# A change to a kernel

A Trainium2 kernel in raw Bass. Each change is traced through the code before it is run; then its result is given, and at the end why.

## The inputs

From the reference program:

~~~python
D_MODEL = 1024
BATCH = 1
SEQ = 1024
DEPTH = 1
N_META = 16
D_CONV = D_MODEL
CONV_WIDTH = 31
HG_HEADS = 8
HG_DK = 128
HG_DV = D_MODEL // HG_HEADS
D_HK = HG_HEADS * HG_DK
D_HV = HG_HEADS * HG_DV
CHUNK = 64
EPS = 1e-6
SPLIT_SIZES = (D_CONV, D_CONV, D_CONV, D_HK, D_HK, D_HV, D_HV, D_MODEL, D_MODEL)
D_IN = D_CONV * 3 + D_HK * 2 + D_HV * 2 + D_MODEL * 2
_first_inputs = first_inputs
_narrow_inputs = first_inputs
LEFT_CHUNKS = 8
BAND = (LEFT_CHUNKS + 1) * CHUNK
ATT_HEAD_DIM = 64
ATT_HEADS = D_MODEL // 128
ATT_WIDTH = ATT_HEADS * ATT_HEAD_DIM
REL_CLIP = 128
CONV_CH = D_MODEL // 4
CONV_K = 3
SG_WIDTH = D_MODEL // 4
SG_GROUPS = 4
SG_GROUP_DIM = SG_WIDTH // SG_GROUPS
SG_BLOCK = 128
GROUP_DIM = 64
MIX_WIDTH = ATT_WIDTH + CONV_CH + SG_WIDTH
N_GROUPS = MIX_WIDTH // GROUP_DIM
IN_WIDTH = 3 * ATT_WIDTH + 3 * CONV_CH + 2 * SG_WIDTH
D_FF = 4 * D_MODEL
_first_inputs_2 = second_inputs
_narrow_inputs_2 = second_inputs
D_MIX = D_MODEL
OFF_Q = 0
def setup_inputs(seed=0):
    out = dict(first_inputs(seed))
    for name, value in second_inputs(seed + 1).items():
        if name != "x":
            out[name + "_2"] = value
    for name, value in third_inputs(seed + 2).items():
        if name != "x":
            out[name + "_3"] = value
    return out
def setup_inputs(seed=0):
    import zlib
    import numpy as np
    out = dict(_drawn_inputs(seed))
    spreads = {}
    factors = {'rel_bias_2': 2.765}
    for name, (base, spread) in spreads.items():
        noise = np.random.default_rng([zlib.crc32(name.encode()), seed]).standard_normal(out[name].shape)
        drawn = base * np.exp(spread * noise) if base else spread * noise
        out[name] = __import__('jax').numpy.asarray(drawn.astype(out[name].dtype))
    for name, factor in factors.items():
        out[name] = (out[name] * factor).astype(out[name].dtype)
    return out
~~~

## The kernel

This version passes the check below. Parts that the changes do not touch are left out, as marked.

~~~python
from contextlib import ExitStack
import numpy as np
import concourse.bass as bass
from concourse import mybir
F = mybir.dt.float32
FR = mybir.dt.float32r
I32 = mybir.dt.int32
ACT = mybir.ActivationFunctionType
ALU = mybir.AluOpType
AX = mybir.AxisListType.X
ADD, SUB, MUL, MAX, MIN = ALU.add, ALU.subtract, ALU.mult, ALU.max, ALU.min
COPY, SQUARE, EXP, SQRT = ACT.Copy, ACT.Square, ACT.Exp, ACT.Sqrt
P = 128
D_MODEL = 1024
T = 1024
KT = 8
META = 16
TM = T + META
TAPS = 31
HIST = TAPS - 1
EPS = 1e-6
# ... lines 22 to 26 left out
BAND = 640
# ... lines 28 to 47 left out
SGU, QKV, SHORT, OUT2, MLP2 = 100, 108, 120, 126, 138
# ... lines 49 to 58 left out
def down_at(base, g, j, hf=0):
# ... lines 60 to 66 left out
POOL_ORDER = (0, 1, 2, 6, 7, 3, 4, 5)
# ... lines 68 to 72 left out
    def tick(self, *key, by=1):
        self.n += by
        assert not self.draft or key not in self.at, key
        self.at[key] = self.n
        return self.sem, by
    def __call__(self, *key):
        return self.sem, (self.at.get(key, 1) if self.draft else self.at[key])
class Transfers:
    def __init__(self, signals):
        self.signals, self.n = signals, 0
    def turn(self):
        s = self.signals[self.n % len(self.signals)]
        self.n += 1
        return s, (s.sem, s.n) if s.n else None
# ... lines 87 to 93 left out
        self.loaded, self.stored = self.loads.done, self.stores.done
        self.hi, self.lo = new("weight_hi"), new("weight_lo")
        self.gemm, self.h_used = new("product_done"), new("tile_used")
        self.h_hi, self.h_lo_v, self.h_lo_p = new("tile_hi"), new("tile_lo_dve"), new("tile_lo_pool")
        self.ev, self.ev_v = new("evacuated_act"), new("evacuated_dve")
        self.sq, self.acc_v, self.acc_p = new("squares"), new("sums_dve"), new("sums_pool")
        self.tok, self.root, self.inv = new("token_sums"), new("token_roots"), new("token_inverses")
        self.bc, self.row, self.nrm = new("rows_spread"), new("rows_kept"), new("normed")
# ... lines 102 to 107 left out
        self.gn_pe, self.gn_act, self.gn_dve = new("group_sums"), new("group_act"), new("group_dve")
        self.at_pe, self.at_act, self.at_dve = new("attention_products"), new("attention_act"), new("attention_dve")
        self.sc_dve = new("short_conv_dve")
# ... lines 111 to 114 left out
class Banks:
    def __init__(self, aps):
        self.aps, self.freed, self.n, self.at = list(aps), [None] * len(aps), 0, {}
    def take(self, key, until):
        s = self.n % len(self.aps)
        self.n += 1
        old, self.freed[s], self.at[key] = self.freed[s], until, self.aps[s]
        return self.aps[s], old
    def of(self, *key):
        return self.at[key]
    def only(self, *aps):
        self.aps, self.freed, self.n = list(aps), [None] * len(aps), 0
class Side:
    def __init__(self):
        self.jobs = []
    def turn(self, n=1):
        for _ in range(n):
            if self.jobs:
                try:
                    next(self.jobs[0])
                except StopIteration:
                    self.jobs.pop(0)
    def add(self, job):
        self.jobs.append(job)
        return job
    def finish(self, job):
        while job in self.jobs:
            self.turn()
# ... lines 143 to 145 left out
def pause(n):
    for _ in range(n):
        yield
# ... lines 149 to 154 left out
def flat(ap):
    return ap.rearrange("p a b -> p (a b)")
# ... lines 157 to 163 left out
def program(nc, A, tables, draft):
# ... lines 165 to 168 left out
    def sb(name, shape, dt=F, scope=ctx):
        return scope.enter_context(nc.sbuf_tensor(name, shape, dt))
# ... lines 171 to 173 left out
    hh = sb("hh", [P, KT, TM], FR)
    hl = sb("hl", [P, KT, TM], FR)
# ... lines 176 to 179 left out
    O = X = MX = Y = B0 = sb("B0", [P, KT, T])
    psum = ctx.enter_context(nc.psum_tensor("psum", [P, 8, 512], F))
# ... lines 182 to 202 left out
    with ExitStack() as s:
        Cb = sb("Cb", [P, KT, T], F, s)
        av = sb("av", [P, 2, HIST + T], F, s)
# ... lines 206 to 211 left out
    with ExitStack() as s:
        qa = sb("qa", [P, 2, T], F, s)
        ka = sb("ka", [P, 2, T], F, s)
        va = sb("va", [P, 2, T], F, s)
        oa = sb("oa", [P, 8, 128], F, s)
        bias = sb("bias", [P, 2, BAND], F, s)
# ... lines 218 to 225 stand in the diff
        sgw = sb("sgw", [P, 4, 128], F, s)
        sgc = sb("sgc", [P, 3, 256], F, s)
# ... lines 228 to 239 left out
    with ExitStack() as s:
# ... lines 241 to 245 left out
        row = sb("row", [4, 2, T], F, s)
# ... lines 247 to 270 left out
    def V(name, i=0, n=1):
        return vec[:, VECS[name][0] + i:VECS[name][0] + i + n]
# ... lines 273 to 275 left out
    ident, ones = C("ident"), C("ones")
    selA8 = C("selA8").rearrange("p (h m) -> p h m", h=8)
    selB8 = C("selB8", 8).rearrange("p (h m) -> p h m", h=8)
# ... lines 279 to 291 stand in the diff
    def spent(i):
        return c.gemm(i, 1 if i in DOWN else 0)
    def free_tile(ver, k):
        last = POOL_ORDER[-1] if ver == "cat" else KT - 1
# ... lines 296 to 298 left out
    def side_of(ap, hf):
        return ap[:, hf * 512:(hf + 1) * 512]
    def on_pool(ver, k):
        return k in GP_TILES and (ver, k) != ("mix", 5)
    def gn_sq(k):
# ... lines 304 to 313 stand in the diff
    def up_buf(tmp6, u):
# ... lines 315 to 328 left out
    def xr_of(m, *hf):
        if not hf:
            return av[:, m % 2, 0:T]
        n = m - 4 + 4 * hf[0]
        return av[:, n // 2 % 2, n % 2 * 512:n % 2 * 512 + 512]
    def square_of(m):
# ... lines 335 to 342 stand in the diff
    CAT_ORDER = (0, 1, 2, 6, 7, 5, 3, 4)
    POOLS = (3, 2, 1, 0)
    def mixed(k):
        return c.at_act("mx", k) if k < 4 else c.gn_dve("y", k - 4, 1)
    def tensor():
        pe = nc.tensor
        side = Side()
        def grab(ring, key, until):
            x, old = ring.take(key, until)
            if old:
                pe.wait_ge(*old)
            return x
        split_in = set()
        def three(pr, hd, i, k, kw, first, final, xh, xl, off, halves=(0, 1)):
            s = i % 2
            if (i, kw // 4) not in split_in:
                split_in.add((i, kw // 4))
                pe.wait_ge(*c.lo(i, kw // 4))
            a, b = wh[:, s, kw * 128:(kw + 1) * 128], wl[:, s, kw * 128:(kw + 1) * 128]
            if hd is not None:
                parts = [(pr[:, j, 0:REST], HEAD + j * REST, REST) for j in range(2)]
                lead = [(hd[:, 0:HEAD], 0, HEAD)]
                groups = [parts, lead] if first else [parts + lead]
            else:
                groups = [[(pr[:, j, :], off + j * 512, 512) for j in halves]]
            for g in groups:
                for n, (w, x) in enumerate(((a, xh), (b, xh), (a, xl))):
                    for out, c0, width in g:
                        ins = pe.matmul(out, w, x[:, k, c0:c0 + width], start=first and n == 0, stop=final and n == 2)
            return ins
        def gemm(i, until, lead=None, ready=None, last=False, order=tuple(range(KT))):
            pr = grab(pairs, (i, 0), until)
            hd = grab(head, (i,), lead) if lead else None
            for n, k in enumerate(order):
                if ready:
                    pe.wait_ge(*low_done(ready, k))
                ins = three(pr, hd, i, k, k, n == 0, n == KT - 1, hh, hl, META)
                if last and n < KT - 1:
                    ins.then_inc(*c.h_used.tick(i, k))
                if n < KT - 1:
                    side.turn()
            ins.then_inc(*c.gemm.tick(i, 0))
            side.turn()
        def gemm_half(i, hf, until, ver=None):
            pr = grab(pairs, (i, 0), until)
            for k in range(KT):
                if ver:
                    pe.wait_ge(*low_done(ver, k, hf))
                ins = three(pr, None, i, k, k, k == 0, k == KT - 1, hh, hl, META, (hf,))
                if k < KT - 1:
# ... lines 393 to 398 stand in the diff
                k = order[n]
                if n == 0:
                    prs[e] = grab(pairs, (i + e, 0), untils[e])
# ... lines 402 to 417 left out
        def spread(st, slot, meta=False):
# ... lines 419 to 524 left out
        job = None
# ... lines 526 to 564 left out
        job = None
# ... lines 566 to 615 left out
        for hf in range(2):
# ... lines 617 to 620 left out
        def group_norm(ks):
# ... lines 622 to 632 left out
            for k in ks:
                for g in range(2):
                    x = grab(aux, ("gb", k, g), c.gn_dve("y", k, g))
                    pe.wait_ge(*c.gn_dve("r", ks[0], g))
                    pe.matmul(x, selB4[:, k, :], R[:, g * 512:(g + 1) * 512],
                              start=True, stop=True).then_inc(*c.gn_pe.tick("row", k, g))
                yield
        def spatial():
# ... lines 641 to 650 left out
            for m in range(2):
                for g in range(2):
                    x = grab(aux, ("mix", m, g), c.sp_dve("add", m, g))
                    pe.wait_ge(*c.sp_dve("b", 7))
                    for b_ in range(4):
                        for n in range(2):
                            ins = pe.matmul(x[64 * n:64 * n + 64, b_ * 128:(b_ + 1) * 128],
                                            vg[:, 4 * g + b_, (2 * m + n) * 64:(2 * m + n + 1) * 64],
                                            sgw[:, 2 * m + n, :], start=True, stop=True)
                    ins.then_inc(*c.sp_pe.tick("mix", m, g))
                    yield
# ... lines 662 to 726 stand in the diff
            for n in range(4):
                until = c.ev("sv", n, hf) if n < 2 else c.ev("su", n - 2, hf)
                gemm_half(SGU + 4 * hf + n, hf, until, "nx2" if n == 0 else None)
            if hf == 0:
# ... lines 731 to 754 stand in the diff
        duo(OUT2, "mix", [c.ev_v("x2", 0), c.ev_v("x2", 1)], order=MIX_ORDER)
# ... lines 756 to 770 left out
        for hf in range(2):
# ... lines 772 to 816 left out
        for hf in range(2):
            last_downs(MLP2, hf, hdh, hdl)
            side.add(rest_square("n6", hf))
        for hf in range(2):
# ... lines 821 to 900 left out
        job = None
# ... lines 902 to 948 left out
        for hf in range(2):
# ... lines 950 to 976 left out
    def scalar():
        se = nc.scalar
        side = Side()
        done = [0]
        def split(n):
            while done[0] <= min(n, NSLAB - 1):
                i = done[0]
                done[0] += 1
                s = i % 2
                se.wait_ge(*c.weight_in[s](i))
                if i >= 2:
                    se.wait_ge(*spent(i - 2))
                se.activation(wh[:, s, :], raw[:, s, :], COPY).then_inc(*c.hi.tick(i))
        def slab(i):
            split(i + 1)
            side.turn(KT)
# ... lines 993 to 1010 left out
        def roots(st, slot, func, meta=False, **kw):
# ... lines 1012 to 1118 left out
        job = None
# ... lines 1120 to 1204 left out
        job = None
# ... lines 1206 to 1275 left out
        def squares_out(m, *hf):
            se.wait_ge(*c.ev_v("out", m, *hf))
            for n, (st, scale) in enumerate((("o1", 1.0), ("o2", V("final_g", m)))):
                dst, x = out_square(m, n), X[:, m, :]
                if m > 3:
                    se.wait_ge(*(c.acc_v(st, 4, *hf) if m == 7 else c.acc_v(st, m - 3)))
                    dst, x = side_of(dst, *hf), side_of(x, *hf)
                se.activation(dst, x, SQUARE, scale=scale).then_inc(*c.sq.tick(st, m, *hf))
        def roots_out(hf):
            ra, rb = (rr[:, z, 4 * hf:4 * hf + 4] for z in range(2))
            se.wait_ge(*c.tok("o", hf))
            se.activation(ra, aux.of("tok", "o", hf)[:, 0:4], SQRT, scale=1.0 / 1024,
                          bias=EPS).then_inc(*c.root.tick("o1", hf))
# ... lines 1289 to 1314 left out
        def group_norm(ks, ready, slot_free, rows_free):
            for n, k in enumerate(ks):
                se.wait_ge(*ready[n])
                se.wait_ge(*slot_free[n])
                se.activation(gn_sq(k), MX[:, 4 + k, :], SQUARE).then_inc(*c.gn_act.tick("sq", k))
                yield
            se.wait_ge(*c.gn_pe("sum", ks[-1]))
            if rows_free:
                se.wait_ge(*rows_free)
            for g in range(2):
                se.activation(group_rows(ks)[:, g * 512:(g + 1) * 512], aux.of("gs", ks[0], g)[0:8, :], SQRT,
                              scale=1.0 / 64, bias=EPS).then_inc(*c.gn_act.tick("root", ks[0], g))
            yield from pause(5 + len(ks))
        def spatial():
            for g in range(2):
                yield from pause(2 if g == 0 else 5)
                for m in range(2):
                    se.wait_ge(*c.sp_pe("t", m, g))
                    se.activation(vg[:, 4 * g:4 * g + 4, 128 * m:128 * (m + 1)], chunks(aux.of("sv", m, g), 4),
                                  COPY).then_inc(*c.sp_act.tick("t", m, g))
# ... lines 1335 to 1337 left out
            se.activation(bag[:, :, 1:2], bag[:, :, 1:2], SQRT, scale=1.0, bias=EPS).then_inc(*c.sp_act.tick("sd"))
            yield
            yield from pause(8 + 8 + 4)
            yield from group_norm([2, 3], [c.sp_dve("mul", 0, 1), c.sp_dve("mul", 1, 1)],
# ... lines 1342 to 1382 stand in the diff
            x = pairs.of(i, 0)[:, hf, :]
            if n < 2:
                se.activation(vg[:, 4 * hf:4 * hf + 4, 128 * m:128 * (m + 1)], chunks(x, 4),
                              ACT.Gelu).then_inc(*c.ev.tick("sv", m, hf))
            else:
                se.wait_ge(*c.stored("xs", 6 + m, hf))
                se.activation(side_of(MX[:, 6 + m, :], hf), x, ACT.Gelu).then_inc(*c.ev.tick("su", m, hf))
# ... lines 1390 to 1395 left out
        job = side.add(spatial())
        for n in range(4):
            slab(SGU + 4 + n)
            gates_in(n, 1)
        for j in range(4):
# ... lines 1401 to 1441 stand in the diff
        high("mix", 7, MX[:, 7, :], mixed(7))
        duo(OUT2)
        side.drain()
        def square(st, m, ready, *hf):
            se.wait_ge(*ready)
            dst, x = square_5(st, m), X[:, m, :]
# ... lines 1448 to 1451 left out
            if hf:
                dst, x = side_of(dst, *hf), side_of(x, *hf)
            se.activation(dst, x, SQUARE).then_inc(*c.sq.tick(st, m, *hf))
        def half_mean_root(st, hf):
            se.wait_ge(*c.tok(st, hf))
            se.activation(rr[:, 0, 4 * hf:4 * hf + 4], aux.of("tok", st, hf)[:, 0:4], SQRT, scale=1.0 / 1024,
                          bias=EPS).then_inc(*c.root.tick(st, hf))
        def mlp_high(k, hf):
            half_high("ff2", k, hf, half_slot(xn, k), c.nrm("ff2", k, hf))
        def relu_half(base, tmp6, u, hf):
            se.wait_ge(*c.gemm(base + 4 * hf + u, 0))
            if 4 * hf + u > 5:
                se.wait_ge(*c.ml_dve("lo", base, u - 2, 0))
            se.activation(up_half(tmp6, u, hf), pairs.of(base + 4 * hf + u, 0)[:, hf, :],
                          ACT.Relu).then_inc(*c.ev.tick("up", base, u, hf))
        def first_ups(base, tmp6, xh, high):
            def up_high(u, hf):
                se.wait_ge(*c.ml_dve("sq", base, u, hf))
# ... lines 1470 to 1530 left out
        for hf, tiles in ((0, ((), (), (), ())), (1, ((), (0, 1), (2, 3, 4), (5, 6)))):
# ... lines 1532 to 1624 left out
        job = side.add(mlstm(0))
# ... lines 1626 to 1752 left out
    def vector():
        ve = nc.vector
        side = Side()
# ... lines 1756 to 1766 left out
        def inverse(st, slot, meta=False):
# ... lines 1768 to 1797 left out
        ve.tensor_tensor(lbv[:, 0, :], lbv[:, 1, :], lbv[:, 2, :], ADD).then_inc(*c.small.tick("sum"))
# ... lines 1799 to 1847 left out
                        ve.tensor_tensor(dst, src, m, MUL).then_inc(*c.hg_dve.tick("A", h, lv, g))
# ... lines 1849 to 1903 left out
        job = None
# ... lines 1905 to 1942 left out
            def add(k):
                ve.wait_ge(*c.sq("cs", k))
                if k > 1:
                    ve.wait_ge(*c.acc_v("cs", k - 1))
                ve.tensor_tensor(accc[:, :], accc[:, :], tmp[:, (23 + k) % 3, :], ADD).then_inc(*c.acc_v.tick("cs", k))
# ... lines 1948 to 1979 left out
        job = None
# ... lines 1981 to 2124 left out
                    ve.scalar_tensor_tensor(y, y, V("gg2", 4 + k), aux.of("gb", k, g), MUL,
                                            MUL).then_inc(*c.gn_dve.tick("y", k, g))
                yield
        def spatial():
# ... lines 2129 to 2137 left out
            ve.reciprocal(bag[:, :, 1:2], bag[:, :, 1:2]).then_inc(*c.sp_dve.tick("inv"))
            yield
            ve.wait_ge(*c.sp_dve("inv"))
            ve.wait_ge(*c.loaded("sgc"))
            for i in range(8):
# ... lines 2143 to 2145 left out
                ve.tensor_tensor(vg[:, i, :], vg[:, i, :], sgc[:, 0, :], MUL).then_inc(*c.sp_dve.tick("g", i))
                ve.wait_ge(*c.sp_dve("g", i))
                ve.tensor_tensor(vg[:, i, :], vg[:, i, :], sgc[:, 1, :], ADD).then_inc(*c.sp_dve.tick("b", i))
                yield
            yield from pause(8)
            for m in range(2):
                for g in range(2):
# ... lines 2153 to 2156 left out
                    ve.tensor_tensor(chunks(u, 4), chunks(aux.of("mix", m, g), 4),
                                     sgc[:, 2:3, m * 128:(m + 1) * 128].to_broadcast([P, 4, 128]),
                                     ADD).then_inc(*c.sp_dve.tick("add", m, g))
                    ve.wait_ge(*c.ev("su", m, g))
                    ve.wait_ge(*c.sp_dve("add", m, g))
# ... lines 2162 to 2211 stand in the diff
                         C("tri").rearrange("p (o t) -> p o t", o=1).to_broadcast([P, 4, 128]),
                         MUL).then_inc(*c.sp_dve.tick("ws"))
        ve.memset(zb[:, 0:2], 0.0).then_inc(*c.sp_dve.tick("pad"))
# ... lines 2215 to 2221 stand in the diff
            yield from group_norm([m])
        for m in range(2):
# ... lines 2224 to 2232 stand in the diff
            for n in (1, 2):
                ve.wait_ge(*c.sc_dve("tap", m, n - 1))
                key = ("tap", m, 1) if n == 1 else ("c", m)
# ... lines 2236 to 2242 stand in the diff
                    low("mix", k, MX[:, k, :])
            ve.wait_ge(*c.ev("bg", m))
            ve.wait_ge(*c.sc_dve("c", m))
            ve.tensor_tensor(y, y, gt[:, 0, :], MUL).then_inc(*c.sc_dve.tick("y", m))
# ... lines 2247 to 2252 left out
        def mixed_in(m, *hf):
            i, x, b = OUT2 + m + (4 * hf[0] if hf else 0), X[:, m, :], xb_of(m)
            ve.wait_ge(*c.gemm(i, 0))
            ve.wait_ge(*c.loaded("xb", m))
# ... lines 2257 to 2260 left out
        def add_mean_square(st, m, *hf):
            acc, y = acc5[:, :], square_5(st, m)
            ve.wait_ge(*c.sq(st, m, *hf))
# ... lines 2264 to 2311 left out
            ve.tensor_tensor(q, q, q, MUL).then_inc(*c.ml_dve.tick("sq", base, u, *hf))
            ve.wait_ge(*c.ml_act("hi", base, u, *hf))
            ve.tensor_tensor(xl, q, fp(xh), SUB).then_inc(*c.ml_dve.tick("lo", base, u, *hf))
# ... lines 2315 to 2344 left out
        for hf, tiles in ((0, {}), (1, {2: (0, 1), 3: (2,), 4: (3, 4), 5: (5,), 6: (6, 7)})):
# ... lines 2346 to 2399 left out
            ve.tensor_scalar(i_, i_, -1.0, None, MUL).then_inc(*c.gt_dve.tick("nm"))
# ... lines 2401 to 2507 left out
        job = None
# ... lines 2509 to 2531 left out
                ve.tensor_tensor(q[:, w:], src[:, w:], src[:, 0:T - w], ADD).then_inc(*c.pl_dve.tick("sum", g, t))
# ... lines 2533 to 2678 left out
            ve.tensor_tensor(x, x, aux.of("row", "m2", hf), SUB).then_inc(*c.nrm.tick("m2", k, hf))
# ... lines 2680 to 2753 left out
        side = Side()
        done = [0]
        def split(n):
            while done[0] <= min(n, NSLAB - 1):
                i = done[0]
                done[0] += 1
                s = i % 2
                gp.wait_ge(*c.hi(i))
                for p in range(2):
                    a = slice(p * 512, (p + 1) * 512)
                    gp.tensor_tensor(wl[:, s, a], raw[:, s, a], fp(wh[:, s, a]), SUB).then_inc(*c.lo.tick(i, p))
        def slab(i):
            split(i + 1)
            side.turn(KT)
# ... lines 2768 to 2822 left out
        job = None
# ... lines 2824 to 2840 left out
        job = None
# ... lines 2842 to 2917 left out
    def sync():
        sp = nc.sync
        side = Side()
# ... lines 2921 to 2928 left out
        def load(key, out, in_):
            s, before = c.loads.turn()
            if before:
                sp.wait_ge(*before)
            sp.dma_start(out, in_).then_inc(*s.tick(*key, by=16))
# ... lines 2934 to 2938 left out
        def slab(i, last=False):
            fetch(i + 2)
            side.turn(KT - 1)
            if last:
                fetch(i + 3)
            side.turn()
# ... lines 2945 to 2989 left out
        def branch(base, name, source, freed):
            load((name, 0), av[:, 0, 0:T], source(0))
            duo(base)
            for m in range(8):
                if m < 7:
                    sp.wait_ge(*freed(m - 1))
# ... lines 2996 to 3014 left out
        for n, (m, hf) in enumerate(tiles):
# ... lines 3016 to 3021 left out
        def keep(*ks):
# ... lines 3023 to 3037 stand in the diff
        load(("sgw",), flat(sgw[:, :, :]), A["sgw"])
        load(("sgc",), flat(sgc[:, :, :]), A["sgc"])
        fetch(SGU + 7)
        keep_half(6, 1)
        keep_half(7, 1)
# ... lines 3043 to 3055 stand in the diff
        sp.wait_ge(*c.stored("xs", 0))
        load(("xb", 0), xs0[:, :], XS[0])
# ... lines 3058 to 3081 left out
        for hf in range(2):
# ... lines 3083 to 3194 left out
    bias = I["rel_bias_2"][0][:, rel]
# ... lines 3196 to 3212 left out
_INS = ("xin", "wts", "vec", "cst", "masks", "bias", "sgw", "sgc", "w_pool")
# ... lines 3214 to 3221 left out
        A = {n: nc.dram_tensor("in_" + n, arrays["in_" + n].shape, F, kind="ExternalInput").ap() for n in _INS}
# ... lines 3223 to 3227 left out
~~~

## The check

Each version is built for the chip and then run in the instruction-level simulator with its race detector on. The run must end, and the outputs must be finite and agree with the reference within bounds. A version can fail by a data race, a semaphore race, a deadlock, NaN or inf, wrong values, a read of memory that it has not written, or a refusal by the build. The simulator fills memory that was never written with NaN and refuses most reads of bytes that still belong to an earlier tile. The race detector takes semaphore waits and drains, with what follows from them, as order. Queue order serves between TensorE's matmuls and transposes, except in the row-tile case below; on another engine it does not order a compute instruction's write after an earlier compute instruction's read, whatever the distance. It also counts as data races, when nothing orders them, two engines on one PSUM bank and 32-partition quadrant, reads included; two matmuls from different row tiles of one tiling mode into one bank and quadrant; and two Pool instructions in which different Q7 cores both read or both write the same 16 partitions, the cores being counted from each operand's start partition. A wait on an engine's compute instruction covers its earlier compute instructions. Most reads of SBUF or PSUM bytes last written under another tensor's name are refused, padding included.

## Change 1, to the kernel above

~~~diff
--- before.py
+++ after.py
@@ -218,8 +218,8 @@
         pp = sb("pp", [P, 3, BAND], F, s)
         pt = sb("pt", [P, 2, BAND], F, s)
         st2 = sb("st2", [P, 4, 8], F, s)
-        ss2 = sb("ss2", [P, 8], F, s)
-        rsum = sb("rsum", [P, 2, 8], F, s)
+        ss2 = sb("ss2", [P, 16], F, s)
+        rsum = sb("rsum", [P, 16], F, s)
         zb = sb("zb", [P, T + 2], F, s)
         gt = sb("gt", [P, 2, T], F, s)
         vg = sb("vg", [P, 8, 256], F, s)
@@ -279,13 +279,15 @@
     selA4 = C("selA4").rearrange("p (t m) -> p t m", t=4)
     selB4 = C("selB4", 8).rearrange("p (t m) -> p t m", t=4)
     pairs = Banks([psum[:, 0:2, :], psum[:, 2:4, :]])
+    lanes = Banks([psum[:, 2, :], psum[:, 3, :]])
     head = Banks([psum[:, 4, :]])
     aux = Banks([psum[:, 5, :], psum[:, 6, :], psum[:, 7, :]])
-    S, TL, PT, OUT = psum[:, 4:6, :], psum[:, 5, 128:256], psum[:, 6, :], psum[:, 7, :]
+    S = [flat(psum[:, 4 * hd:4 * hd + 2, :]) for hd in range(2)]
+    OUT = S[1][:, 640:768]
+    PT = [flat(psum[:, 6:8, :])[:, 0:640], flat(psum[:, 6:8, :])[:, 640:1024], S[0][:, 640:896]]
     LB, OML = lbv[:, 1, :], lbv[:, 2, :]
     i_, f_, a_, u_, w_ = row[:, 0, :], row[:, 1, :], pb[0:4, 0, :], pb[0:4, 1, :], h3[0:4, :]
     shf = kd3[0:4, :]
-    osq = vg[:, :, 0:64]
     decay = work[:, 4, :]
     def lev(lv):
         return work[:, lv % 4, 0:T]
@@ -304,10 +306,12 @@
         return gt[:, 0 if k == 2 else 1, :]
     def group_rows(ks):
         return zb[0:8, 2:] if 2 in ks else qa[0:8, 0, :]
-    def pp_slot(j, n):
-        return pp[:, (16 * j + n) % 3, :]
-    def pt_slot(j, n):
-        return pt[:, (16 * j + n) % 2, :]
+    def pp_slot(n, hd):
+        z = 2 * (n % 2) + hd
+        return pp[:, z, :] if z < 3 else flat(vg[:, :, :])[:, 0:BAND]
+    def pt_slot(n, hd):
+        a = BAND * (1 + hd)
+        return flat(vg[:, :, :])[:, a:a + BAND] if n % 2 else pt[:, hd, :]
     def gate_buf(m):
         return (sg[:, 1, 0:T], sg[:, 1, 0:T], sg[:, 1, 0:T], sg[:, 1, 0:T], av[:, 0, 0:T], av[:, 1, 0:T],
                 sg[:, 1, 0:T], av[:, 0, 0:T])[m]
@@ -335,8 +339,10 @@
         return t7[:, (0, 0, 1, 3, 4, 5, 0, 1)[m], :] if m else acc7[:, :]
     sums = t7[:, 2, :]
     def keys(i):
-        n = min(BAND, 128 * (i % 8 + 1))
-        return n, 128 * (i % 8 + 1) - n
+        n = min(BAND, 128 * (i + 1))
+        return n, 128 * (i + 1) - n
+    def turned(n, hd):
+        return min(384, keys(n)[0]) if hd else keys(n)[0]
     taps = flat(psum[:, 6:8, :])
     KEEP_X = (6, 7, 4, 5, 0, 1, 2, 3)
     MIX_ORDER = (0, 1, 2, 3, 4, 6, 7, 5)
@@ -393,6 +399,15 @@
                     side.turn()
             ins.then_inc(*c.gemm.tick(i, 0))
             side.turn()
+        def gemm_halves(i, untils):
+            for hf in range(2):
+                grab(lanes, (i, hf), untils[hf])
+                for k in range(KT):
+                    ins = three(psum[:, 2:4, :], None, i, k, k, k == 0, k == KT - 1, hh, hl, META, (hf,))
+                    if k < KT - 1:
+                        side.turn()
+                ins.then_inc(*(c.gemm.tick(i, 0) if hf else c.gemm.tick(i, "left")))
+                side.turn()
         def duo(i, ver, untils, lead=None, order=tuple(range(KT))):
             prs, hds = [None, None], [None, None]
             for e, n in duo_steps():
@@ -662,65 +677,66 @@
             yield from group_norm([2, 3])
         def attention(j):
             s = j % 2
-            sp = flat(S)
-            if j:
-                pe.wait_ge(*c.at_act("mx", j - 1))
             pe.wait_ge(*c.ev("av", j))
             for n in range(8):
-                ins = pe.transpose(sp[:, n * 128:(n + 1) * 128], va[:, s, n * 128:(n + 1) * 128], ident)
+                ins = pe.transpose(S[1][:, n * 128:(n + 1) * 128], va[:, s, n * 128:(n + 1) * 128], ident)
             ins.then_inc(*c.at_pe.tick("vT", j))
             yield
-            for n in range(18):
-                if n < 16:
-                    hd, i = n // 8, n % 8
+            for n in range(10):
+                if n < 8:
                     nk, k0 = keys(n)
-                    lo = 64 * hd
                     if n == 0:
                         pe.wait_ge(*c.at_act("vT", j))
+                        if j:
+                            pe.wait_ge(*c.at_act("mx", j - 1))
                     else:
-                        pe.wait_ge(*c.at_dve("max", j, n - 1))
-                    if nk > 512 and n >= 2 and keys(n - 2)[0] > 512:
-                        pe.wait_ge(*c.at_act("tail", j, n - 2))
-                    for a0 in range(0, nk, 512):
-                        wd = min(512, nk - a0)
-                        ins = pe.matmul(sp[:, a0:a0 + wd], qa[lo:lo + 64, s, i * 128:(i + 1) * 128],
-                                        ka[lo:lo + 64, s, k0 + a0:k0 + a0 + wd], start=True, stop=True)
+                        pe.wait_ge(*(c.at_dve("o", j, n - 3) if n > 2 else c.at_dve("max", j, n - 1, 1)))
+                    for a0 in range(0, nk, 256):
+                        wd = min(256, nk - a0)
+                        for hd in range(2):
+                            lo = 64 * hd
+                            ins = pe.matmul(S[hd][:, a0:a0 + wd], qa[lo:lo + 64, s, n * 128:(n + 1) * 128],
+                                            ka[lo:lo + 64, s, k0 + a0:k0 + a0 + wd], start=True, stop=True)
                     ins.then_inc(*c.at_pe.tick("qk", j, n))
-                if n >= 2:
-                    m = n - 2
-                    hd, i = m // 8, m % 8
-                    nk = min(BAND, 128 * (i + 1))
-                    kt = i + 1 - nk // 128
-                    pe.wait_ge(*c.at_act("pT", j, m))
-                    if m == 0 and j:
-                        pe.wait_ge(*c.at_dve("o", j - 1, 1))
-                    if m == 8:
-                        pe.wait_ge(*c.at_dve("o", j, 0))
-                    for b_ in range(nk // 128):
-                        a0 = (kt + b_) * 128 + 64 * hd
-                        ins = pe.matmul(OUT[:, 64 * i:64 * i + 64], pt_slot(j, m)[:, b_ * 128:(b_ + 1) * 128],
-                                        va[:, s, a0:a0 + 64], start=(b_ == 0), stop=(b_ == nk // 128 - 1))
-                    ins.then_inc(*c.at_pe.tick("pv", j, m))
-                if 1 <= n < 17:
+                yield
+                if 1 <= n < 9:
                     m = n - 1
-                    nk = min(BAND, 128 * (m % 8 + 1))
-                    p = pp_slot(j, m)
-                    pe.wait_ge(*c.at_act("exp", j, m))
-                    if nk > 512:
-                        pe.transpose(TL, p[:, 512:640], ident).then_inc(*c.at_pe.tick("tail", j, m))
+                    nk = keys(m)[0]
                     if m:
-                        pe.wait_ge(*c.at_act("pT", j, m - 1))
-                    elif j:
-                        pe.wait_ge(*c.at_act("pT", j - 1, 15))
-                    for b_ in range(min(512, nk) // 128):
-                        ins = pe.transpose(PT[:, b_ * 128:(b_ + 1) * 128], p[:, b_ * 128:(b_ + 1) * 128], ident)
+                        pe.wait_ge(*c.at_act("pT", j, m - 1, 1))
+                    for hd in range(2):
+                        pe.wait_ge(*c.at_act("exp", j, m, hd))
+                        for b_ in range(nk // 128):
+                            x, z = (PT[2], b_ - 3) if hd and b_ > 2 else (PT[hd], b_)
+                            if hd and b_ == 3:
+                                pe.wait_ge(*(c.at_dve("max", j, n, 0) if n < 8 else c.at_dve("pT", j, 6)))
+                            ins = pe.transpose(x[:, z * 128:(z + 1) * 128],
+                                               pp_slot(m, hd)[:, b_ * 128:(b_ + 1) * 128], ident)
                     ins.then_inc(*c.at_pe.tick("pT", j, m))
                 yield
-            yield
-            yield
-            pe.wait_ge(*c.at_dve("tn", j, 1))
+                for hd in range(2):
+                    if n >= 2:
+                        m = n - 2
+                        nk, k0 = keys(m)
+                        pe.wait_ge(*c.at_act("pT", j, m, hd))
+                        if hd == 0:
+                            if n < 8:
+                                pe.wait_ge(*c.at_dve("max", j, n, 1))
+                            elif m:
+                                pe.wait_ge(*c.at_dve("o", j, m - 1))
+                        elif nk > 384:
+                            pe.wait_ge(*c.at_dve("pT", j, m))
+                        for b_ in range(nk // 128):
+                            a0 = k0 + b_ * 128 + 64 * hd
+                            ins = pe.matmul(OUT[:, 64 * hd:64 * hd + 64], pt_slot(m, hd)[:, b_ * 128:(b_ + 1) * 128],
+                                            va[:, s, a0:a0 + 64], start=(b_ == 0), stop=(b_ == nk // 128 - 1))
+                        if hd:
+                            ins.then_inc(*c.at_pe.tick("pv", j, m))
+                    yield
+            yield from pause(4)
+            pe.wait_ge(*c.at_dve("tn", j))
             for i in range(8):
-                ins = pe.transpose(sp[:, i * 128:(i + 1) * 128], oa[:, i, :], ident)
+                ins = pe.transpose(S[0][:, i * 128:(i + 1) * 128], oa[:, i, :], ident)
             ins.then_inc(*c.at_pe.tick("mx", j))
         job = None
         for hf in range(2):
@@ -731,24 +747,34 @@
                 side.drain()
                 job = side.add(spatial())
         for j in range(4):
-            gemm(QKV + 3 * j, c.ev("aq", j))
-            gemm(QKV + 3 * j + 1, c.ev("ak", j))
-            gemm(QKV + 3 * j + 2, c.ev("av", j))
+            for n, name in enumerate(("aq", "ak", "av")):
+                if j:
+                    gemm_halves(QKV + 3 * j + n, [c.ev(name, j, 0), c.ev(name, j)])
+                else:
+                    gemm(QKV + n, c.ev(name, 0))
             side.finish(job)
             if j == 0:
                 for point in aux.freed:
                     pe.wait_ge(*point)
+                lanes.freed = [c.ev("ak", 0), c.ev("ak", 0)]
+                assert pairs.n % 2 == 1
             job = side.add(attention(j))
         def tile_norm(m):
             pe.wait_ge(*c.at_act("mx", 3))
             yield from group_norm([m])
         for m in range(2):
             i = SHORT + 3 * m
-            gemm(i, c.ev("cg", m))
-            gemm(i + 1, c.ev_v("xh", m))
-            gemm(i + 2, c.ev("bg", m), last=(m == 1))
+            gemm_halves(i, [c.ev("cg", m, 0), c.ev("cg", m)])
             if m == 0:
+                gemm_halves(i + 1, [c.ev_v("xh", m, 0), c.ev_v("xh", m)])
+                gemm_halves(i + 2, [c.ev("bg", m, 0), c.ev("bg", m)])
+                side.finish(job)
                 side.add(tile_norm(0))
+            else:
+                pairs.only(psum[:, 0:2, :], psum[:, 2:4, :])
+                pairs.freed = [c.at_act("mx", 3), c.ev("cg", 1)]
+                gemm(i + 1, c.ev_v("xh", m))
+                gemm(i + 2, c.ev("bg", m), last=True)
         side.drain()
         side.add(pause(1))
         side.add(tile_norm(1))
@@ -1342,41 +1368,39 @@
                                   [c.sp_dve("mul", 1, 0), c.sp_dve("mul", 1, 1)], None)
         def attention(j):
             s = j % 2
-            sp = flat(S)
             se.wait_ge(*c.at_pe("vT", j))
-            se.activation(va[:, s, :], sp, COPY).then_inc(*c.at_act.tick("vT", j))
-            yield
-            for n in range(18):
-                if 1 <= n < 17:
-                    m = n - 1
-                    nk, _ = keys(m)
-                    q = pt_slot(j, m)
-                    if m >= 2:
-                        se.wait_ge(*c.at_pe("pv", j, m - 2))
-                    elif j:
-                        se.wait_ge(*c.at_pe("pv", j - 1, 14 + m))
-                    if nk > 512:
-                        se.wait_ge(*c.at_pe("tail", j, m))
-                        se.activation(q[:, 512:640], TL, COPY).then_inc(*c.at_act.tick("tail", j, m))
-                    se.wait_ge(*c.at_pe("pT", j, m))
-                    w3 = min(512, nk)
-                    se.activation(q[:, 0:w3], PT[:, 0:w3], COPY).then_inc(*c.at_act.tick("pT", j, m))
-                if n < 16:
-                    nk, _ = keys(n)
-                    p = pp_slot(j, n)
-                    se.wait_ge(*c.at_dve("nm", j, n))
-                    se.activation(p[:, 0:nk], p[:, 0:nk], EXP, bias=st2[:, n % 4, 1:2],
-                                  accum_out=rsum[:, n // 8, n % 8:n % 8 + 1]).then_inc(*c.at_act.tick("exp", j, n))
-                if n in (9, 17):
-                    hd = n // 16
-                    se.wait_ge(*c.at_dve("ss", j, hd))
-                    se.activation(ss2[:, :], ss2[:, :], SQRT, scale=1.0 / 64, bias=EPS).then_inc(*c.at_act.tick("ss", j, hd))
+            se.activation(va[:, s, :], S[1], COPY).then_inc(*c.at_act.tick("vT", j))
+            yield
+            for n in range(10):
                 yield
-            yield
-            yield
+                for hd in range(2):
+                    if n < 8:
+                        p = pp_slot(n, hd)[:, 0:keys(n)[0]]
+                        se.wait_ge(*c.at_dve("nm", j, n, hd))
+                        se.activation(p, p, EXP, bias=st2[:, 2 * (n % 2) + hd, 1:2],
+                                      accum_out=rsum[:, 2 * n + hd:2 * n + hd + 1]).then_inc(*c.at_act.tick("exp", j, n, hd))
+                    yield
+                if 1 <= n < 9:
+                    se.wait_ge(*c.at_pe("pT", j, n - 1))
+                    for hd in range(2):
+                        w = turned(n - 1, hd)
+                        se.activation(pt_slot(n - 1, hd)[:, 0:w], PT[hd][:, 0:w],
+                                      COPY).then_inc(*c.at_act.tick("pT", j, n - 1, hd))
+                yield
+            se.wait_ge(*c.at_dve("s", j))
+            se.activation(ss2[:, :], ss2[:, :], SQRT, scale=1.0 / 64).then_inc(*c.at_act.tick("ss", j))
+            yield from pause(4)
             se.wait_ge(*c.at_pe("mx", j))
             se.wait_ge(*c.stored("xs", j))
-            se.activation(MX[:, j, :], sp, COPY, scale=V("gg2", j)).then_inc(*c.at_act.tick("mx", j))
+            se.activation(MX[:, j, :], S[0], COPY, scale=V("gg2", j)).then_inc(*c.at_act.tick("mx", j))
+        def slab_halves(i, evict):
+            split(i + 1)
+            side.turn(9)
+            se.wait_ge(*c.gemm(i, "left"))
+            evict(0)
+            side.turn(7)
+            se.wait_ge(*c.gemm(i, 0))
+            evict(1)
         def gates_in(n, hf):
             i, m = SGU + 4 * hf + n, n % 2
             se.wait_ge(*c.gemm(i, 0))
@@ -1401,41 +1425,50 @@
             s = j % 2
             for n, (name, dst, scale) in enumerate((("aq", qa, 0.125), ("ak", ka, 1.0), ("av", va, 1.0))):
                 i = QKV + 3 * j + n
-                slab(i)
-                se.wait_ge(*c.gemm(i, 0))
-                if j >= 2 and n == 0:
-                    se.wait_ge(*c.at_pe("pv", j - 2, 15))
-                se.activation(dst[:, s, :], flat(pairs.of(i, 0)), COPY, scale=scale).then_inc(*c.ev.tick(name, j))
+                def evict(hf):
+                    if j >= 2 and n == 0 and hf == 0:
+                        se.wait_ge(*c.at_pe("pv", j - 2, 7))
+                    se.activation(side_of(dst[:, s, :], hf), lanes.of(i, hf), COPY,
+                                  scale=scale).then_inc(*(c.ev.tick(name, j) if hf else c.ev.tick(name, j, 0)))
+                if j:
+                    slab_halves(i, evict)
+                else:
+                    slab(i)
+                    se.wait_ge(*c.gemm(i, 0))
+                    se.activation(dst[:, s, :], flat(pairs.of(i, 0)), COPY, scale=scale).then_inc(*c.ev.tick(name, j))
             side.finish(job)
             job = side.add(attention(j))
         def tile_norm(m):
             yield from group_norm([m], [c.sc_dve("y", m)], [c.gn_pe("sum", 3 if m == 0 else 0)],
-                                  c.at_pe("pv", 2, 15) if m == 0 else c.gn_pe("row", 0, 1))
+                                  c.at_pe("pv", 2, 7) if m == 0 else c.gn_pe("row", 0, 1))
             if m == 1:
                 high("mix", 5, MX[:, 5, :], mixed(5))
         for m in range(2):
             i = SHORT + 3 * m
-            slab(i)
-            se.wait_ge(*c.gemm(i, 0))
+            def evict_cg(hf):
+                if hf == 0:
+                    se.wait_ge(*(c.sc_dve("c", 0) if m else c.gn_pe("row", 3, 1)))
+                se.activation(zb[:, 2 + 512 * hf:514 + 512 * hf], lanes.of(i, hf),
+                              COPY).then_inc(*(c.ev.tick("cg", m) if hf else c.ev.tick("cg", m, 0)))
+            def evict_bg(hf):
+                if hf == 0:
+                    se.wait_ge(*c.gn_pe("sum", 2))
+                se.activation(side_of(gt[:, 0, :], hf), lanes.of(i + 2, hf),
+                              COPY).then_inc(*(c.ev.tick("bg", 0) if hf else c.ev.tick("bg", 0, 0)))
+            slab_halves(i, evict_cg)
             if m == 0:
-                se.wait_ge(*c.gn_pe("row", 3, 1))
+                split(i + 2)
+                side.turn(16)
+                slab_halves(i + 2, evict_bg)
+                side.finish(job)
+                side.add(tile_norm(0))
             else:
-                se.wait_ge(*c.sc_dve("c", 0))
-            se.activation(zb[:, 2:], flat(pairs.of(i, 0)), COPY).then_inc(*c.ev.tick("cg", m))
-            slab(i + 1)
-            if m == 0:
-                slab(i + 2)
-            else:
+                slab(i + 1)
                 side.drain()
                 last_slab(i + 2, "mix", {k: (MX[:, k, :], mixed(k)) for k in (0, 1, 2, 3, 4, 6)})
-            se.wait_ge(*c.gemm(i + 2, 0))
-            if m == 0:
-                se.wait_ge(*c.gn_pe("sum", 2))
-            else:
+                se.wait_ge(*c.gemm(i + 2, 0))
                 se.wait_ge(*c.sc_dve("y", 0))
-            se.activation(gt[:, 0, :], flat(pairs.of(i + 2, 0)), COPY).then_inc(*c.ev.tick("bg", m))
-            if m == 0:
-                side.add(tile_norm(0))
+                se.activation(gt[:, 0, :], flat(pairs.of(i + 2, 0)), COPY).then_inc(*c.ev.tick("bg", m))
         split(OUT2 + 1)
         side.add(tile_norm(1))
         side.turn()
@@ -2162,50 +2195,56 @@
                     ve.tensor_tensor(y, y, u, MUL).then_inc(*c.sp_dve.tick("mul", m, g))
                     yield
             yield from group_norm([2, 3])
-        def wide(ap):
-            return ap.rearrange("p (t o) -> p t o", o=1).to_broadcast([P, 8, 64])
+        def heads_of(ap):
+            return ap.rearrange("p t (h d) -> p (t h) d", h=2)
         def attention(j):
-            sp = flat(S)
-            yield
-            for n in range(18):
-                m = n - 2
-                if n < 16:
-                    nk, _ = keys(n)
-                    hd = n // 8
-                    mx, nm = (st2[:, n % 4, z:z + 1] for z in range(2))
-                    if n % 8 == 0:
-                        ve.wait_ge(*c.loaded("bias", 2 * j + hd))
-                    if n >= 3:
-                        ve.wait_ge(*c.at_pe("pT", j, n - 3))
-                    elif j:
-                        ve.wait_ge(*c.at_pe("pT", j - 1, 13 + n))
-                    ve.wait_ge(*c.at_pe("qk", j, n))
-                    if nk > 512 and n and keys(n - 1)[0] > 512:
-                        ve.wait_ge(*c.at_act("tail", j, n - 1))
-                    ve.tensor_tensor_reduce(pp_slot(j, n)[:, 0:nk], sp[:, 0:nk], bias[:, hd, BAND - nk:BAND], 1.0,
-                                            -3.0e38, ADD, MAX, mx).then_inc(*c.at_dve.tick("max", j, n))
-                    ve.wait_ge(*c.at_dve("max", j, n))
-                    ve.tensor_scalar(nm, mx, -1.0, None, MUL).then_inc(*c.at_dve.tick("nm", j, n))
-                if m in (7, 15):
-                    hd = m // 8
-                    oh = oa[:, :, 64 * hd:64 * hd + 64]
-                    ve.wait_ge(*c.at_act("exp", j, m))
-                    ve.reciprocal(rsum[:, hd, :], rsum[:, hd, :]).then_inc(*c.at_dve.tick("r", j, hd))
+            yield
+            for n in range(10):
+                if n < 8:
+                    nk = keys(n)[0]
+                    for hd in range(2):
+                        slot = 2 * (n % 2) + hd
+                        mx, nm = (st2[:, slot, z:z + 1] for z in range(2))
+                        if n == 0:
+                            ve.wait_ge(*c.loaded("bias", 2 * j + hd))
+                        if n >= 2:
+                            ve.wait_ge(*c.at_pe("pT", j, n - 2))
+                        elif j:
+                            ve.wait_ge(*c.at_pe("pT", j - 1, 6 + n))
+                        ve.wait_ge(*c.at_pe("qk", j, n))
+                        ve.tensor_tensor_reduce(pp_slot(n, hd)[:, 0:nk], S[hd][:, 0:nk], bias[:, hd, BAND - nk:BAND],
+                                                1.0, -3.0e38, ADD, MAX, mx).then_inc(*c.at_dve.tick("max", j, n, hd))
+                        ve.wait_ge(*c.at_dve("max", j, n, hd))
+                        ve.tensor_scalar(nm, mx, -1.0, None, MUL).then_inc(*c.at_dve.tick("nm", j, n, hd))
+                yield
+                if 1 <= n < 9 and keys(n - 1)[0] > 384:
+                    nk = keys(n - 1)[0]
+                    ve.wait_ge(*c.at_pe("pT", j, n - 1))
+                    ve.tensor_copy(pt_slot(n - 1, 1)[:, 384:nk], PT[2][:, 0:nk - 384]).then_inc(*c.at_dve.tick("pT", j, n - 1))
+                yield
+                yield
+                if n >= 2:
+                    m = n - 2
                     ve.wait_ge(*c.at_pe("pv", j, m))
-                    if j and hd == 0:
+                    if j and m == 0:
                         ve.wait_ge(*c.at_pe("mx", j - 1))
-                    ve.wait_ge(*c.at_dve("r", j, hd))
-                    ve.tensor_tensor(oh, OUT.rearrange("p (t c) -> p t c", t=8), wide(rsum[:, hd, :]),
-                                     MUL).then_inc(*c.at_dve.tick("o", j, hd))
-                    ve.wait_ge(*c.at_dve("o", j, hd))
-                    ve.tensor_tensor(osq, oh, oh, MUL).then_inc(*c.at_dve.tick("sq", j, hd))
-                    ve.wait_ge(*c.at_dve("sq", j, hd))
-                    ve.tensor_reduce(ss2[:, :], osq, AX, ADD).then_inc(*c.at_dve.tick("ss", j, hd))
-                    ve.wait_ge(*c.at_act("ss", j, hd))
-                    ve.reciprocal(ss2[:, :], ss2[:, :]).then_inc(*c.at_dve.tick("ri", j, hd))
-                    ve.wait_ge(*c.at_dve("ri", j, hd))
-                    ve.tensor_tensor(oh, oh, wide(ss2[:, :]), MUL).then_inc(*c.at_dve.tick("tn", j, hd))
+                    ve.tensor_copy(oa[:, m, :], OUT).then_inc(*c.at_dve.tick("o", j, m))
+                    ve.wait_ge(*c.at_dve("o", j, m))
+                    for hd in range(2):
+                        x, z = oa[:, m, 64 * hd:64 * hd + 64], 2 * m + hd
+                        ve.tensor_tensor_reduce(flat(vg[:, :, :])[:, 1920 + 64 * hd:1984 + 64 * hd], x, x, 1.0, 0.0, MUL,
+                                                ADD, ss2[:, z:z + 1]).then_inc(*c.at_dve.tick("ss", j, z))
                 yield
+            ve.wait_ge(*c.at_act("exp", j, 7, 1))
+            ve.tensor_tensor(rsum[:, :], rsum[:, :], rsum[:, :], MUL).then_inc(*c.at_dve.tick("r", j))
+            ve.wait_ge(*c.at_dve("r", j))
+            ve.scalar_tensor_tensor(ss2[:, :], rsum[:, :], 64.0 * EPS, ss2[:, :], MUL, ADD).then_inc(*c.at_dve.tick("s", j))
+            ve.wait_ge(*c.at_act("ss", j))
+            ve.reciprocal(ss2[:, :], ss2[:, :]).then_inc(*c.at_dve.tick("ri", j))
+            ve.wait_ge(*c.at_dve("ri", j))
+            ve.tensor_tensor(heads_of(oa[:, :, :]), heads_of(oa[:, :, :]),
+                             ss2[:, :].rearrange("p (t o) -> p t o", o=1).to_broadcast([P, 16, 64]),
+                             MUL).then_inc(*c.at_dve.tick("tn", j))
             yield
         ve.wait_ge(*c.loaded("sgw"))
         ve.tensor_tensor(sgw[:, :, :], sgw[:, :, :],
@@ -2215,7 +2254,7 @@
         job = side.add(spatial())
         side.turn(32)
         for j in range(4):
-            side.turn(24)
+            side.turn(48 if j else 24)
             side.finish(job)
             job = side.add(attention(j))
         def tile_norm(m):
@@ -2224,9 +2263,18 @@
             i = SHORT + 3 * m
             y = MX[:, 4 + m, :]
             side.turn(16)
-            ve.wait_ge(*c.gemm(i + 1, 0))
             ve.wait_ge(*c.ev("cg", m))
-            ve.tensor_tensor(zb[:, 2:], zb[:, 2:], flat(pairs.of(i + 1, 0)), MUL).then_inc(*c.ev_v.tick("xh", m))
+            if m == 0:
+                for hf in range(2):
+                    side.turn(7 if hf else 9)
+                    z = zb[:, 2 + 512 * hf:514 + 512 * hf]
+                    ve.wait_ge(*(c.gemm(i + 1, 0) if hf else c.gemm(i + 1, "left")))
+                    ve.tensor_tensor(z, z, lanes.of(i + 1, hf),
+                                     MUL).then_inc(*(c.ev_v.tick("xh", 0) if hf else c.ev_v.tick("xh", 0, 0)))
+            else:
+                side.turn(8)
+                ve.wait_ge(*c.gemm(i + 1, 0))
+                ve.tensor_tensor(zb[:, 2:], zb[:, 2:], flat(pairs.of(i + 1, 0)), MUL).then_inc(*c.ev_v.tick("xh", m))
             ve.wait_ge(*c.ev_v("xh", m))
             ve.wait_ge(*c.stored("xs", 4 + m))
             ve.tensor_scalar(y, zb[:, 0:T], V("cw2", m), None, MUL).then_inc(*c.sc_dve.tick("tap", m, 0))
@@ -2236,7 +2284,8 @@
                 ve.scalar_tensor_tensor(y, zb[:, n:n + T], V("cw2", 2 * n + m), y, MUL,
                                         ADD).then_inc(*c.sc_dve.tick(*key))
             if m == 0:
-                side.turn(8)
+                side.turn(16)
+                side.finish(job)
             else:
                 side.drain()
                 for k in (0, 1, 2, 4):
@@ -3023,15 +3072,11 @@
             for k in ks:
                 sp.wait_ge(*c.nrm("x1", k, 1))
                 store(("xs", k), XS[k], X[:, k, :])
-        def attention(j):
-            yield
-            for n in range(18):
-                if n in (0, 8):
-                    if j:
-                        sp.wait_ge(*c.at_dve("max", j - 1, n + 7))
-                    load(("bias", 2 * j + n // 8), bias[:, n // 8, :], A["bias"][2 * j + n // 8])
-                yield
-            yield
+        def biases(j):
+            for hd in range(2):
+                if j:
+                    sp.wait_ge(*c.at_dve("max", j - 1, 7, hd))
+                load(("bias", 2 * j + hd), bias[:, hd, :], A["bias"][2 * j + hd])
         fetch(SGU + 3)
         keep_half(6, 0)
         keep_half(7, 0)
@@ -3043,13 +3088,11 @@
         for n, ks in enumerate((KEEP_X[2:4], KEEP_X[4:6], KEEP_X[6:8])):
             fetch(QKV + n)
             keep(*ks)
-        job = None
         for j in range(4):
-            for n in range(3):
-                slab(QKV + 3 * j + n)
-            if job:
-                side.finish(job)
-            job = side.add(attention(j))
+            slab(QKV + 3 * j)
+            slab(QKV + 3 * j + 1)
+            biases(j)
+            slab(QKV + 3 * j + 2)
         for i in range(SHORT, SHORT + 6):
             slab(i, last=(i == SHORT + 5))
         side.drain()
~~~

### Trace

1. Hunks in order.
 - `ss2` becomes [P,16], `rsum` [P,16].
 - New ring `lanes` (banks 2, 3). `S[0]` is banks 0-1, `S[1]` banks 4-5, `OUT` bank 5 columns 128-255. `PT[0]` is bank 6 plus bank 7 columns 0-127, `PT[1]` bank 7 columns 128-511, `PT[2]` bank 1 columns 128-383.
 - `pp_slot`/`pt_slot` borrow `vg`; `keys`, `turned` change.
 - `gemm_halves` is new.
 - PE, ACT and DVE `attention` handle both heads per row block.
 - QKV for j>0 and part of SHORT evict by halves.
 - SP replaces its attention job with `biases`.

2. Space and slots. Growth is 32 bytes in `ss2`. `flat(vg)` has 2048 columns: slot 3 of pp uses 0-639, odd pt slots 640-1279 and 1280-1919, the scratch 1920-2047. They are disjoint. Could spatial still read `vg`? DVE's spatial adds need `aux.of("mix", ...)`, and `qk` is issued after the mix matmuls, so `qk(0)` covers them.

3. Startup banks. `assert pairs.n % 2 == 1` after three takes means slots 0, 1, 0: `ak` lies in banks 2-3, `av` in 0-1. `lanes.freed` holds `ev("ak", 0)` and attention waits `ev("av", j)`. The earlier take count is left out; the slab number 108 is even, which agrees. Each `gemm_halves` takes two lanes, so hf 0 is always bank 2 and hf 1 bank 3, matching `halves=(hf,)`.

4. PE row n=0. `vT` writes banks 4-5. For j>0 no mx wait precedes it; is S[1] still read? The previous job waited `at_dve("tn", j-1)`, behind the last `o` read. `qk(0)` waits `vT` and `mx(j-1)`, which clears S[0].

5. `qk` row tiles: head 0 uses partitions 0-63 into banks 0-1, head 1 uses 64-127 into 4-5, so different row tiles never share a bank. Widths for nk=640 are 256, 256, 128, each inside a bank. The tick sits on the last matmul; the Trainium skill (TensorE page) states matmuls complete in program order, so it covers head 0.

6. Middle row n=5. `qk(5)` waits `o(2)`. DVE order in iteration 4 is max(4,0), max(4,1), copy pT(3), o(2), so S, PT[2] and OUT are all read. The transposes for m=4 wait `pT(3,1)` on ACT for banks 6-7; the block b_=3 of head 1 goes to bank 1 and waits `max(5,0)`, behind DVE's copy of pT(3) too. PV(3) writes bank 5 after `max(5,1)`, which also covers o(2). No two engines meet in a bank.

7. Ends. n=1, 2 wait `max(n-1,1)`; OUT and PT[2] are unused then. n=8: PT[2] for m=7 waits DVE `pT(6)`, later than max(7,0); PV(6) waits `o(5)`. n=9: PV(7) waits `o(6)`. PV head 1 waits DVE `pT(m)` for columns 384 up; ACT writes `turned`=384. Every column is written before its read. The start/stop groups in bank 5 are sequential.

8. SBUF reuse. `max(n,hd)` overwrites pp after `pT(n-2)`, itself behind both exps, so `st2` slot 2*(n%2)+hd is free as well. ACT's pt write at n-1 waits PE `pT(n-1)`, issued after PV(n-3). The scratch is rewritten after the wait on `o(m)`, which covers the earlier ss instruction. For the next j, `ss2` is safe because `qk(j,0)` follows mx, which follows tn. `rsum` is rewritten by ACT only after its wait on `s`.

9. Arithmetic. The raw output o, with row sum r, is normalised as o / sqrt((sum o² + 64·EPS·r²)/64), equal to (o/r)/sqrt(mean((o/r)²)+EPS). Column z = 2m+hd agrees in exp, ss and `heads_of` (strides 128 and 64 merge into 16 rows). DVE waits `exp(7,1)` before squaring `rsum`, and `r` before `s`. `tensor_tensor_reduce` takes only one PSUM input.

10. Deadlock by turns. PE: vT turn 1, qk 2+4n, pT 3+4n, PV 4+4n and 5+4n, final transposes 46. ACT: exps 3+4n, 4+4n, copies 5+4n, root 42, mx 46. DVE: max 2+4n, copy 3+4n, o 5+4n, tail 42. Every dependency points to an equal or earlier turn without a cycle. PE gives "left" after 7 turns, and ACT waits for it after 9. PE gives the full gemm after turn 15, and ACT waits after 16. PE's turn 16 precedes its next grab. This closes.

11. `biases(j)`: SP waits `max(j-1,7,hd)`, reached at turn 30, inside slab 3j+1. Slab 3j+2 was already fetched by `slab(QKV+3j)`, so nothing upstream starves. DVE waits both loads at n=0.

12. SHORT m=0. DVE waits the full `cg`, then multiplies halves from banks 2 and 3; PE regrabs after `xh(0,0)` and `xh(0)`. At DVE turn 25 "left" is already out (PE turn 23), at turn 32 the full product (PE turn 31). `zb`'s old rows are protected by `gn_pe("row",3,1)`, and `gt[:,0]` by `gn_pe("sum",2)`. ACT runs `ss` at turn 42, after the first `bg` half, and DVE then finishes.

13. SHORT m=1. `pairs.only` gives banks 0-1 behind `mx(3)` and 2-3 behind `ev("cg",1)`; hf 1's eviction follows hf 0's. `zb` waits `sc_dve("c",0)`. `tile_norm(0)` uses `qa` rows after `pv(2,7)` and banks 4-7 after `mx(3)`. Parity after two takes is even. Part of the norm code is left out, but its aux waits follow mx.

14. Key names: every printed user of the old `max`, `pv`, `pT`, `o` keys is changed; users in left-out lines cannot be checked. The riskiest new access is PT[2] in bank 1, shared with S[0]; it is closed by `c.at_dve("max", j, n, 0)`, by `pT(6)` at the end, and by `o(n-3)` before the next qk. No fault was found, so the forecast is a pass.

Verdict before the run: it passes the check (chance of passing: 84 in 100).

### Result

The version passed the check. It also gave the right result on a Trainium2 chip.

## Why change 1 passed

A near version failed with a data race:

~~~text
PsumBankConflict: PSUM bank conflict (core 0): PE WRITE(psum) and the earlier DVE READ(psum) both use PSUM bank 1, partitions 0-31, and nothing orders them: the earlier instruction is DVE instruction #927 and engine PE is only synchronized with DVE instructions through #926.
Prior Instruction I-23638 : DVE TensorCopy wait:S[attention_products]>=21 out=[dt.float32@pt_set+1024:[[1280, 128], [1, 256]]] in=[dt.float32@psum_set+640:[[4096, 128], [1, 256]]]  update:S[attention_dve]++1
[cut]
~~~

From that version to this one:

~~~diff
--- before.py
+++ after.py
@@ -709,6 +709,6 @@
                         for b_ in range(nk // 128):
                             x, z = (PT[2], b_ - 3) if hd and b_ > 2 else (PT[hd], b_)
-                            if hd and b_ == 3 and n < 8:
-                                pe.wait_ge(*c.at_dve("max", j, n, 0))
+                            if hd and b_ == 3:
+                                pe.wait_ge(*(c.at_dve("max", j, n, 0) if n < 8 else c.at_dve("pT", j, 6)))
                             ins = pe.transpose(x[:, z * 128:(z + 1) * 128],
                                                pp_slot(m, hd)[:, b_ * 128:(b_ + 1) * 128], ident)
~~~

PT[2] lies in PSUM bank 1, at `S[0][:, 640:896]`. DVE copies head 1's tail blocks from it, and PE later transposes the next row's tail into it. For m = 4 to 6, `max(m+1, 0)` stands in DVE's order after copy pT(m-1), so waiting on it covers that read; at m = 3 row 2 has only 384 columns and no such copy, and the wait covers `max(4, 0)`'s own read of bank 1. At m = 7 no later `max` exists, and this version waits on `c.at_dve("pT", j, 6)`.

The near version kept only `if hd and b_ == 3 and n < 8:`. Counting PE ticks for j = 0, value 21 is pT(6). The blamed TensorCopy waits for 21, reads 256 columns at psum offset 640, and writes pt at 1024 = 640 + 384. It is therefore DVE's pT(6) copy. The PE write is very likely the m = 7, head 1, b_ = 3 transpose. PE knew DVE only through #926, which fits the `nm(7,1)` instruction before the copy, reached through `exp(7,1)`.

The deciding rule is the check's: two engines on one bank and quadrant need an order. The PSUM page gives it for hardware too. The added wait supplies the order, and this version also ran right on a chip.

The trace in hindsight. The forecast was right. Step 7 decided it, naming DVE `pT(6)` as the wait for the m = 7 tail; step 14 called that access the riskiest, and the near run agrees. Recounted: PE turns 2+4n to 5+4n and 46, DVE turns 2+4n, 3+4n, 5+4n and 42, the max(7) turn 30, the vg columns, and the 32 bytes of growth. Step 3 partly leaned on the parity of slab number 108, since the earlier takes are left out, and steps 13 and 14 on unprinted norm code and key users. The passing run settles those doubts for this build.

To carry over. When a software-pipelined loop reuses a PSUM bank behind a wait on the next iteration's instruction, check the last iteration, where that instruction does not exist, for a wait covering the other engine's last read.
